# A change to a kernel

A Trainium2 kernel in raw Bass. Each change is traced through the code before it is run; then its result is given, and at the end why.

## The inputs

From the reference program:

~~~python
D_MODEL = 1024
BATCH = 1
SEQ = 128
DEPTH = 2
DEC_BATCH = 1
DEC_SEQ = 512
PAST_LEN = 128
GRID_W = 64
HEAD_DIM = 64
N_HEADS = 8
N_KV_HEADS = 2
ATTN_WIDTH = N_HEADS * HEAD_DIM
KV_WIDTH = N_KV_HEADS * HEAD_DIM
POOL_WIDTH = D_MODEL - ATTN_WIDTH
POOL_WINDOWS = (2, 4, 8, 16)
N_POOL_GROUPS = 4
POOL_GROUP_DIM = POOL_WIDTH // N_POOL_GROUPS
IN_WIDTH = ATTN_WIDTH + 2 * KV_WIDTH + POOL_WIDTH
D_FF = 2816
CONV_WIDTH = 3
Q_BLOCK = 128
ROPE_THETA = 10000.0
EPS = 1e-6
N_MOD = 6
kernel_name = 'hybrid_attn_pool_diffusion_trunk'
_drawn_inputs = setup_inputs
def setup_inputs(seed: int = 0) -> dict:
    key = jax.random.key(seed)
    ks = jax.random.split(key, 24)
    nrm = jax.random.normal
    f32 = jnp.float32
    d = D_MODEL
    return {
        'x_prompt': nrm(ks[0], (BATCH, SEQ, d), f32),
        'x_sample': nrm(ks[1], (DEC_BATCH, DEC_SEQ, d), f32),
        'cache_k': nrm(ks[2], (DEC_BATCH, DEPTH, PAST_LEN, N_KV_HEADS, HEAD_DIM), f32),
        'cache_v': nrm(ks[3], (DEC_BATCH, DEPTH, PAST_LEN, N_KV_HEADS, HEAD_DIM), f32),
        'c': nrm(ks[4], (DEC_BATCH, d), f32),
        'c_ctx': nrm(ks[5], (d,), f32),
        'w_mod': nrm(ks[6], (DEPTH, d, N_MOD * d), f32) * (0.5 * d ** -0.5),
        'b_mod': nrm(ks[7], (DEPTH, N_MOD * d), f32) * 0.01,
        'norm1_g': 1.0 + 0.05 * nrm(ks[8], (DEPTH, d), f32),
        'w_in': nrm(ks[9], (DEPTH, d, IN_WIDTH), f32) * d ** -0.5,
        'q_norm_g': 1.0 + 0.05 * nrm(ks[10], (DEPTH, HEAD_DIM), f32),
        'k_norm_g': 1.0 + 0.05 * nrm(ks[11], (DEPTH, HEAD_DIM), f32),
        'w_pool': nrm(ks[12], (DEPTH, N_POOL_GROUPS, POOL_GROUP_DIM, POOL_GROUP_DIM), f32) * POOL_GROUP_DIM ** -0.5,
        'pool_scale': 1.0 + 0.05 * nrm(ks[13], (DEPTH, POOL_WIDTH), f32),
        'w_out': nrm(ks[14], (DEPTH, d, d), f32) * d ** -0.5,
        'norm2_g': 1.0 + 0.05 * nrm(ks[15], (DEPTH, d), f32),
        'w_up': nrm(ks[16], (DEPTH, d, 2 * D_FF), f32) * d ** -0.5,
        'conv_w': nrm(ks[17], (DEPTH, CONV_WIDTH, 2 * D_FF), f32) * CONV_WIDTH ** -0.5,
        'conv_b': nrm(ks[18], (DEPTH, 2 * D_FF), f32) * 0.01,
        'w_down': nrm(ks[19], (DEPTH, D_FF, d), f32) * D_FF ** -0.5,
        'final_norm_g': 1.0 + 0.05 * nrm(ks[20], (d,), f32),
    }
def setup_inputs(seed=0):
    import zlib
    import numpy as np
    out = dict(_drawn_inputs(seed))
    spreads = {}
    factors = {'cache_k': 8.0,
     'cache_v': 6.665,
     'b_mod': 3.696,
     'q_norm_g': 8.0,
     'pool_scale': 3.926,
     'conv_b': 8.0}
    for name, (base, spread) in spreads.items():
        noise = np.random.default_rng([zlib.crc32(name.encode()), seed]).standard_normal(out[name].shape)
        drawn = base * np.exp(spread * noise) if base else spread * noise
        out[name] = __import__('jax').numpy.asarray(drawn.astype(out[name].dtype))
    for name, factor in factors.items():
        out[name] = (out[name] * factor).astype(out[name].dtype)
    return out
~~~

## The kernel

This version passes the check below. Parts that the changes do not touch are left out, as marked.

~~~python
from contextlib import ExitStack
import numpy as np
import concourse.bass as bass
from concourse import mybir
F32 = mybir.dt.float32
F32R = mybir.dt.float32r
ALU = mybir.AluOpType
ACT = mybir.ActivationFunctionType
AX_X = mybir.AxisListType.X
P = 128
HALF = P // 2
QUAD = 32
# ... lines 13 to 19 left out
def shape_constants(n_prompt, n_sample, head_dim):
    ident = np.eye(P, dtype=np.float32)
# ... lines 22 to 37 left out
    fold = np.tile(np.eye(QUAD), (P // QUAD, P // QUAD))
# ... lines 39 to 41 left out
def build(nc, x_prompt, x_sample, cache_k, cache_v, c, c_ctx, w_mod, b_mod, norm1_g, w_in,
          q_norm_g, k_norm_g, w_pool, pool_scale, w_out, norm2_g, w_up, conv_w, conv_b,
          w_down, final_norm_g, consts, y_prompt, y_sample, new_k, new_v):
    DEPTH, D, IN_WIDTH = w_in.shape
# ... lines 46 to 55 left out
    NK = D // P
# ... lines 57 to 61 left out
    N_MOD = 6
# ... lines 63 to 88 left out
        at = 0 if b == 1 else NH // 2
# ... lines 90 to 96 left out
    GROUP_END = {end: i for i, (end, _, _) in enumerate(GROUPS)}
    with ExitStack() as ctx:
        def sb(name, shape, dt=F32, at=ctx):
            return at.enter_context(nc.sbuf_tensor(name, shape, dt))
        def sem(name):
            return ctx.enter_context(nc.semaphore(name))
# ... lines 103 to 106 left out
        mod_raw = sb("mod_raw", [P, 2, D])
        mod_acc = sb("mod_acc", [P, 2, D])
        mod_part = sb("mod_part", [P, 2, D // QUAD])
        n_const = consts.shape[1]
        cst = sb("cst", [P, n_const])
        ident, head_ones, ones = (cst[:, i * P:(i + 1) * P] for i in range(3))
        cos, sin = (cst[:, 3 * P + i * TS:3 * P + (i + 1) * TS] for i in range(2))
        fold = cst[:, n_const - P:n_const]
        edge = cst[:, 3 * P + 2 * TS:n_const - P].rearrange("p (g s e c) -> p g s e c", g=NPOOL, s=2, e=2)
        vec = sb("vec", [P, DEPTH, 3, P])
        mod = sb("mod", [P, DEPTH, N_MOD, 2, NK])
        gain = sb("gain", [P, DEPTH, 2, 2, NK])
# ... lines 119 to 125 left out
        ssum = sb("ssum", [P, T])
        v_feat = sb("v_feat", [P, T])
        prob = [sq[:, 0, :], sq[:, 1, :], v_feat[:, :]]
        small = sb("small", [P, 3, 4])
# ... lines 130 to 137 stand in the diff
        XE_SCALAR, XE_VECTOR = [4, 6], [0, 1, 2, 3, 5, 7]
        with ExitStack() as inputs:
            in_hi = sb("in_hi", [P, NK, T], F32R, at=inputs)
            in_lo = sb("in_lo", [P, NK, T], F32R, at=inputs)
            with ExitStack() as own:
# ... lines 143 to 150 stand in the diff
            with ExitStack() as own:
                qk = sb("qk", [P, 3, T], at=own)
                k_rstd = sb("k_rstd", [P, T], at=own)
                keys = sb("keys", [P, T + PAST], at=own)
                q_st = sb("q_st", [P, NH, T], F32R, at=own)
                k_hi = sb("k_hi", [P, KV // HD, T + PAST], F32R, at=own)
                k_lo = sb("k_lo", [P, KV // HD, T + PAST], F32R, at=own)
                rope = sb("rope", [P, 2, TS], at=own)
                prob_t = sb("prob_t", [P, 2, T], at=own)
# ... lines 160 to 162 left out
                U_W = U_S + TS + PAD
                u = sb("u", [P, NPOOL, U_W], at=own)
                tree = sb("tree", [P, 2, U_W], at=own)
            prob_place = [prob_t[:, 0, :], prob_t[:, 1, :], tree[:, 0, 0:T], tree[:, 1, 0:T]]
            with ExitStack() as own:
                conv = sb("conv", [P, 2, T], at=own)
                act_hi = sb("act_hi", [P, FG, T], F32R, at=own)
                act_lo = sb("act_lo", [P, FG, T], F32R, at=own)
                silu_a = sb("silu_a", [P, T], at=own)
                w_own_up = [act_lo[:, :, :].rearrange("p g t -> p (g t)")[:, T + i * NK * P:T + (i + 1) * NK * P]
                            .rearrange("p (k n) -> p k n", k=NK) for i in range(6)]
        with ExitStack() as own:
            yout = sb("yout", [P, NT, D], at=own)
            yf = sb("yf", [P, 2, T], at=own)
        pair = [ctx.enter_context(nc.psum_tensor(f"pair{i}", [P, 2 * 512], F32)) for i in range(4)]
# ... lines 178 to 180 left out
        V_BMOD, V_CONVB, V_N1, V_N2, V_PS, V_QG, V_KG = (0, 0), (0, 48), (0, 92), (0, 100), (0, 108), (0, 112), (0, 113)
# ... lines 182 to 185 left out
        def v(L, place, i, n=1):
            return vec[:, L, place[0], ds(place[1] + i, n)]
        s_const, s_rows, s_x = sem("const_loaded"), sem("rows_loaded"), [sem(f"x_loaded{b}") for b in range(5)]
        s_crow = sem("cond_rows_loaded")
        s_vec_t, s_vec = sem("vec_transposed"), sem("vec_ready")
        s_cond, s_eps = sem("cond_ready"), sem("eps_ready")
# ... lines 192 to 198 stand in the diff
        s_lin, s_free = sem("lin_done"), sem("lin_free")
        s_gain, s_mfirst = sem("gain_ready"), sem("first_used")
        s_xsq = sem("x_squares_summed")
        s_mraw = [sem(f"mod_loaded{i}") for i in range(2)]
        s_macc, s_mred, s_mod = sem("mod_accumulated"), sem("mod_reduced"), sem("mod_ready")
# ... lines 204 to 224 left out
        s_first, s_const0 = [sem(f"first_loaded{i}") for i in range(8)], sem("ident_loaded")
# ... lines 226 to 241 left out
        def o_place(G):
            _, b, pairs = GROUPS[G]
            at = ((G // 2 + (1 if b == 0 else 0)) % 2) * 512
            src = pair[3][:, at:at + len(pairs) * P].rearrange("p (t c) -> p t c", t=len(pairs))
# ... lines 246 to 277 left out
        def _(sp):
            def load_w(n, s, src, nk):
                if not isinstance(n, int) or n >= 2:
                    sp.wait_ge(s_wlo, n - 1)
                sp.dma_start(w_raw[:, s, 0:nk, :], src).then_inc(s_raw[s], 16)
            def load_mod(C, k, s):
                if C is None:
                    return
                if not isinstance(k, int) or unit(C, k) >= 2:
# ... lines 287 to 303 stand in the diff
            def load_in(L, n):
                load_w(tile_in(L) + n, n % 2, w_in_v[L][:, :, IN_COLUMN[n]:IN_COLUMN[n] + P], NK)
            def load_out(L, m):
                load_w(tile_out(L) + m, m % 2, w_out_v[L][:, :, m * P:(m + 1) * P], NK)
            for i, src in enumerate((c_ctx, c.rearrange("a d -> (a d)"))):
                sp.dma_start(cond_rows[i * NK:(i + 1) * NK, :], src.rearrange("(r c) -> r c", c=P)).then_inc(s_crow, 16)
            sp.dma_start(ident, consts[:, 0:P]).then_inc(s_const0, 16)
            sp.dma_start(fold, consts[:, n_const - P:n_const]).then_inc(s_const0, 16)
# ... lines 312 to 321 stand in the diff
            load_second(0)
            load_second(1)
            for L in range(DEPTH):
                if L > 0:
                    sp.wait_ge(s_o, L * NU)
                sp.dma_start(past[:, 0, :], cache_k[0, L].rearrange("t h d -> t (h d)")).then_inc(s_past, 16)
                sp.dma_start(past[:, 1, :], cache_v[0, L].rearrange("t h d -> t (h d)")).then_inc(s_past, 16)
                sp.dma_start(wp[:, :, :], w_pool[L].rearrange("g c d -> c g d")).then_inc(s_wp, 16)
                for n in range(N_IN):
                    if n + 4 < N_IN:
                        load_in(L, n + 4)
# ... lines 333 to 336 left out
                if L == 0:
                    sp.wait_ge(s_second, NK)
# ... lines 339 to 357 left out
                for g in range(NG):
                    A, B, C = mlp_chunks(L, g)
# ... lines 360 to 387 left out
                    elif L + 1 < DEPTH:
                        for n in range(4):
                            load_in(L + 1, n)
            for i, b in enumerate(Y_VECTOR):
                sp.wait_ge(s_yn, i + 1)
                dst = y_prompt[0] if b == 0 else y_sample[0, (b - 1) * P:b * P, :]
                sp.dma_start(dst, yout[:, b, :]).then_inc(s_out, 16)
            sp.wait_ge(s_out, 16 * (NT + 2 * DEPTH))
        @block.gpsimd
        def _(pool):
# ... lines 398 to 405 left out
            def add_squares(i, m):
# ... lines 407 to 411 left out
                pool.tensor_tensor(ssum[:, :], ssum[:, :], sq_slot(m), ALU.add).then_inc(s_ss, 1)
            def sq_slot(m):
                return sq[:, m % 2, :]
            def add_halves(i):
                pool.wait_ge(s_ss, adds(i - 1) + NK - 2)
                pool.wait_ge(s_sqa, 2 * i - 1)
                pool.tensor_tensor(ssum[:, A_LO:A_HI], ssum[:, A_LO:A_HI], sq[:, 0, A_LO:A_HI], ALU.add).then_inc(s_ssa, 1)
                for m in range(NK - 2, NK if i % 2 == 1 else NK - 1):
                    pool.wait_ge(s_ss, adds(i - 1) + m)
                    pool.wait_ge(s_sq, (i - 1) * NK + m + 1)
                    pool.tensor_tensor(ssum[:, 0:EDGE], ssum[:, 0:EDGE], sq[:, m % 2, 0:EDGE], ALU.add).then_inc(s_ss, 1)
            pool.memset(cond_cols, 0.0).then_inc(s_c32z, 1)
            for L in range(DEPTH):
                if L > 0:
                    pool.wait_ge(s_lin, tile_in(L))
                else:
                    pool.wait_ge(s_mfirst, NK)
                    pool.wait_ge(s_sd, 1)
                    pool.wait_ge(s_xt, NK)
                    pool.wait_ge(s_vec, DEPTH)
                for at in (0, U_P + TP, U_S + TS):
                    pool.memset(u[:, :, at:at + PAD], 0.0).then_inc(s_upad, 1)
                done = L * sum(range(1, NPOOL + 1))
# ... lines 435 to 437 left out
                for g in range(NPOOL):
                    pool.wait_ge(s_u, 2 * (L * NPOOL + g + 1))
                    src, lo, hi = u[:, g, :], 0, U_W
                    for r in range(g + 1):
                        left, right = (1, 0) if r == 0 else (2 ** (r - 1), 2 ** (r - 1))
                        lo, hi = lo + left, hi - right
# ... lines 444 to 448 left out
                        pool.tensor_tensor(dst[:, lo:hi], src[:, lo - left:hi - left], src[:, lo + right:hi + right],
                                           ALU.add).then_inc(s_tstep, 1)
                        done += 1
                        src = dst
                    pool.wait_ge(s_tstep, done)
                    for s, (at, n) in enumerate(((U_P, TP), (U_S, TS))):
                        for e_, a0 in enumerate((at, at + n - PAD)):
                            pool.tensor_tensor(src[:, a0:a0 + PAD], src[:, a0:a0 + PAD], edge[:, g, s, e_, :],
                                               ALU.mult).then_inc(s_tree, 1)
                for e in range(NE):
# ... lines 459 to 463 left out
                    pool.tensor_tensor(rope[:, 1, :], rope[:, 0, :], sin, ALU.mult).then_inc(s_rp, 1)
                    pool.tensor_tensor(tgt, tgt, cos, ALU.mult).then_inc(s_rp, 1)
                    pool.wait_ge(s_rp, 2 * E + 2)
                    pool.tensor_tensor(tgt, tgt, rope[:, 1, :], ALU.add).then_inc(s_qk, 1)
# ... lines 468 to 471 left out
                for g in range(NG):
                    def gate(j, L=L, g=g):
# ... lines 474 to 476 left out
                        pool.tensor_tensor(silu_a[:, :], silu_a[:, :], conv[:, 1, :], ALU.mult).then_inc(s_act, 1)
# ... lines 478 to 489 left out
        def _(act_e):
            def hi(n, s, nk):
# ... lines 492 to 494 left out
                act_e.activation(w_hi[:, s, 0:nk, :], w_raw[:, s, 0:nk, :], ACT.Copy).then_inc(s_whi, 1)
            def slot_loads(n, s):
                return n // 2 + 1 if isinstance(n, int) else (n - s) // 2 + 1
            def hi_own(n):
                s = n % 2
                act_e.wait_ge(s_raw[s], 16 * slot_loads(n, s))
                act_e.activation(own_place(n)[0], w_raw[:, s, 0:NK, :], ACT.Copy).then_inc(s_whi, 1)
            def hi_at(base, i, s, nk):
                act_e.wait_ge(s_raw[s], 16 * (i + (base // 2 + 1)))
                act_e.wait_ge(s_lin, 2 * i + (base + s - 1))
                act_e.activation(w_hi[:, s, 0:nk, :], w_raw[:, s, 0:nk, :], ACT.Copy).then_inc(s_whi, 1)
# ... lines 506 to 520 left out
            def std_a(i):
                act_e.wait_ge(s_stata, i)
                act_e.activation(rtok[:, A_TILES[0]:NT], pair[3][:, A_TILES[0]:NT], ACT.Sqrt, bias=eps[:, 0:1],
                                 scale=1.0 / D).then_inc(s_sda, 1)
            def std_b(i):
                act_e.wait_ge(s_stat, i)
                act_e.activation(rtok[:, 0:A_TILES[0]], pair[3][:, 0:A_TILES[0]], ACT.Sqrt, bias=eps[:, 0:1],
                                 scale=1.0 / D).then_inc(s_sd, 1)
            def norm(i, L, which, n, upd, early, after):
# ... lines 530 to 536 left out
                act_e.wait_ge(s_mod, L * N_MOD + 3 * which + 1)
                for k in range(NK):
                    for ci, a, b in SEG_A:
                        act_e.wait_ge(s_nta, (i - 1) * NK + k + 1)
                        act_e.activation(in_hi[:, k, a:b], norm_t[:, k % 2, a:b], ACT.Identity,
                                         bias=mod[:, L, 3 * which, ci, k:k + 1]).then_inc(s_hhia, 1)
# ... lines 543 to 552 left out
                for k in range(NK):
                    for ci, a, b in SEG_B:
                        act_e.wait_ge(s_nt, 2 * (i * NK + k) + 1 + ci)
                        act_e.activation(in_hi[:, k, a:b], norm_t[:, k % 2, a:b], ACT.Identity,
                                         bias=mod[:, L, 3 * which, ci, k:k + 1]).then_inc(s_hhi, 1)
                if early:
                    act_e.wait_ge(s_raw[1], 16 * slot_loads(n + 5, 1))
                    act_e.wait_ge(s_lin, n + 2)
                    act_e.activation(w_hi[:, 1, 0:NK, :], w_raw[:, 1, 0:NK, :], ACT.Copy).then_inc(s_whi, 1)
            for src, at, n, t in ((b_mod, 0, 48, 0), (conv_b, 48, 44, 0), (norm1_g, 92, NK, 0), (norm2_g, 100, NK, 0),
                                  (pool_scale, 108, NPOOL, 0)):
                act_e.dma_start(rows[at:at + n, :, t, :], src.rearrange("l (r c) -> r l c", c=P)).then_inc(s_rows, 16)
            act_e.wait_ge(s_vec_t, 1)
            act_e.wait_ge(s_c32z, 1)
            act_e.activation(cond_cols[:, :, 0:2], pair[2][0:P, 0:2 * NK].rearrange("p (c k) -> p k c", c=2),
                             ACT.Silu).then_inc(s_c32, 1)
            act_e.activation(cond[:, :, :].rearrange("p a b -> p (a b)"), pair[2][0:P, 0:2 * NK], ACT.Silu).then_inc(s_cond, 1)
            for src, at in ((q_norm_g, 112), (k_norm_g, 113)):
                for i in range(2):
                    act_e.dma_start(rows[at:at + 1, :, 0, i * HD:(i + 1) * HD],
                                    src.rearrange("l (r c) -> r l c", r=1)).then_inc(s_rows, 16)
# ... lines 574 to 584 left out
            for k in XE_SCALAR:
                act_e.wait_ge(s_xt, k + 1)
                act_e.activation(x[:, k, :], pair[k % 2][:, 0:T], ACT.Copy).then_inc(s_xe, 1)
            act_e.wait_ge(s_eps, 2)
            act_e.wait_ge(s_xsq, NT)
            act_e.activation(rtok[:, :], rtok[:, :], ACT.Sqrt, bias=eps[:, 0:1], scale=1.0 / D).then_inc(s_sd, 1)
            for L in range(DEPTH):
                act_e.wait_ge(s_vec_t, L + 2)
                for t in range(3):
                    ins = act_e.activation(vec[:, L, t, 0:N_ROWS[t]], pair[L][:, t * P:t * P + N_ROWS[t]], ACT.Copy)
                ins.then_inc(s_vec, 1)
# ... lines 596 to 605 stand in the diff
                    act_e.wait_ge(s_h, 2 * (k - 1))
                for ci, a, b in SEG:
                    act_e.activation(sq[:, k % 2, a:b], xhat[:, k, a:b], ACT.Identity,
                                     scale=gain[:, 0, 0, ci, k:k + 1],
                                     bias=mod[:, 0, 0, ci, k:k + 1]).then_inc(s_nt, 1)
                act_e.wait_ge(s_nt, 2 * (k + 1))
                act_e.activation(in_hi[:, k, :], sq[:, k % 2, :], ACT.Copy).then_inc(s_hhi, 2)
            for L in range(DEPTH):
# ... lines 614 to 622 left out
                def q_hi(e, heads=(0, 1)):
                    act_e.wait_ge(s_qk, L * NE + e + 1)
                    for i in heads:
                        a = i * HALF
                        act_e.activation(q_st[a:a + HALF, 2 * (e - 1) + i, :], qk[a:a + HALF, e % 3, :],
                                         ACT.Copy).then_inc(s_qs_hi, 1)
                for n in range(N_IN):
                    N = tile_in(L) + n
                    if L == 0 and n == NK + 1:
                        act_e.wait_ge(s_second, NK)
                        act_e.activation(second_rows, pair[3][:, 512:1024], ACT.Copy).then_inc(s_srow, 1)
                    act_e.wait_ge(s_lin, N + 1)
                    e = e_of(n)
                    if e is not None:
# ... lines 637 to 639 left out
                        elif L > 0:
# ... lines 641 to 646 left out
                        if e == 0:
                            act_e.activation(qk[:, 0, :], lin[n % 2], ACT.Copy).then_inc(s_free, 1)
                        else:
                            act_e.activation(qk[:, e % 3, :], lin[n % 2], ACT.Copy, scale=v(L, V_QG, 0)).then_inc(s_free, 1)
                    elif n == IN_V:
                        act_e.activation(v_feat[:, :], lin[n % 2], ACT.Copy).then_inc(s_free, 1)
# ... lines 653 to 656 left out
                    if n == IN_Q + 1:
# ... lines 658 to 661 left out
                        act_e.activation(val[:, :, :], pair[2][:, 0:T].rearrange("p (t c) -> p t c", t=NT),
                                         ACT.Copy).then_inc(s_val, 1)
                        act_e.activation(keys[:, TP:TP + PAST], pair[2][:, T:T + P], ACT.Copy).then_inc(s_pk, 1)
# ... lines 665 to 668 left out
                        for g in range(KV // HD):
                            for a in (g * HALF, (1 - g) * HALF):
                                act_e.activation(k_hi[a:a + HALF, g, :], keys[g * HALF:(g + 1) * HALF, :],
                                                 ACT.Copy).then_inc(s_ks_hi, 1)
                    if n == IN_Q + 2:
                        act_e.wait_ge(s_kt, L + 1)
                        act_e.activation(k_out[:, :], pair[2][:, T:T + P], ACT.Copy).then_inc(s_kout, 1)
# ... lines 676 to 687 left out
                for i in range(NU + 4):
# ... lines 689 to 701 left out
                    if 2 <= i < NU + 2:
# ... lines 703 to 707 left out
                        act_e.activation(prob_place[j % 4][:, 0:nkeys], pair[2][:, 0:nkeys], ACT.Copy).then_inc(s_pte, 1)
                    if i - 4 in GROUP_END:
                        src, dst = o_place(GROUP_END[i - 4])
                        act_e.wait_ge(s_o, L * NU + i - 3)
                        act_e.activation(in_hi[dst], src, ACT.Copy).then_inc(s_ohi, 1)
# ... lines 713 to 768 left out
            def gained(m, a, b, upto, sem_):
                act_e.wait_ge(s_yt, upto)
                act_e.activation(yf[:, m % 2, a:b], x[:, m, a:b], ACT.Copy, scale=v(0, V_FIN, m)).then_inc(sem_, 1)
# ... lines 772 to 796 left out
        def _(dve):
# ... lines 798 to 801 left out
            def o_low(L, G):
                src, dst = o_place(G)
                dve.wait_ge(s_ohi, L * NO + G + 1)
                dve.tensor_tensor(in_lo[dst], src, in_hi[dst].bitcast(F32), ALU.subtract).then_inc(s_olo, 1)
            def lo(n, s, nk):
                dve.wait_ge(s_whi, n + 1)
                if isinstance(n, int) and n in OWN:
                    hi_, lo_ = own_place(n)
                    dve.tensor_tensor(lo_, w_raw[:, s, 0:nk, :], hi_.bitcast(F32), ALU.subtract).then_inc(s_wlo, 1)
                    return
                dve.tensor_tensor(w_lo[:, s, 0:nk, :], w_raw[:, s, 0:nk, :], w_hi[:, s, 0:nk, :].bitcast(F32),
                                  ALU.subtract).then_inc(s_wlo, 1)
# ... lines 814 to 818 left out
            def mod_unit_at(C, k, s, half, first, conds=(0, 1)):
# ... lines 820 to 824 left out
                for ci in conds:
                    if first:
                        dve.tensor_scalar(mod_acc[:, ci, :], mod_raw[:, s, :], cond[:, ci, 0:1], None,
                                          ALU.mult).then_inc(s_macc, 1)
                    else:
                        dve.wait_ge(s_macc, 2 * k + (2 * unit(C, 0) + ci - 1))
                        dve.scalar_tensor_tensor(out=mod_acc[:, ci, :], in0=mod_raw[:, s, :],
                                                 scalar=cond[:, ci, ds(k, 1)], in1=mod_acc[:, ci, :],
                                                 op0=ALU.mult, op1=ALU.add).then_inc(s_macc, 1)
# ... lines 834 to 842 left out
            def mod_finish(C):
                if C is None:
                    return
                L, ch = C // N_MOD, C % N_MOD
# ... lines 847 to 862 left out
                ins.then_inc(s_mod, 1)
                if ch % 3 == 1:
                    dve.wait_ge(s_mod, C + 1)
# ... lines 866 to 869 left out
                    ins.then_inc(s_gain, 1)
            def norm(i, L, which, n, res, C, early, after):
                def scaled(k, half):
                    for ci, a, b in SEG_A if half == 0 else SEG_B:
# ... lines 874 to 878 left out
                        dve.scalar_tensor_tensor(out=norm_t[:, k % 2, a:b], in0=x[:, k, a:b],
                                                 scalar=gain[:, L, which, ci, k:k + 1], in1=lin[3][:, a:b],
                                                 op0=ALU.mult, op1=ALU.mult).then_inc(s_nta if half == 0 else s_nt, 1)
                def low(k, half):
                    for ci, a, b in SEG_A if half == 0 else SEG_B:
# ... lines 884 to 887 left out
                        dve.scalar_tensor_tensor(out=in_lo[:, k, a:b], in0=norm_t[:, k % 2, a:b],
                                                 scalar=mod[:, L, 3 * which, ci, k:k + 1],
                                                 in1=in_hi[:, k, a:b].bitcast(F32),
                                                 op0=ALU.add, op1=ALU.subtract).then_inc(s_ha if half == 0 else s_h, 1)
# ... lines 892 to 900 left out
                dve.wait_ge(s_gain, 2 * L + which + 1)
# ... lines 902 to 930 left out
            def residual_a(i, s, L, ch, m):
                dve.wait_ge(s_lina, 2 * (i - 1) + s + 1)
                for ci, a, b in SEG_A:
                    ins = dve.scalar_tensor_tensor(out=x[:, m, a:b], in0=lin[s][:, a:b],
                                                   scalar=mod[:, L, ch, ci, m:m + 1], in1=x[:, m, a:b],
                                                   op0=ALU.mult, op1=ALU.add)
                ins.then_inc(s_xa, 1)
            def residual_b(N, s, L, ch, m):
                dve.wait_ge(s_lin, N + 1)
                for ci, a, b in SEG_B:
                    ins = dve.scalar_tensor_tensor(out=x[:, m, a:b], in0=lin[s][:, a:b],
                                                   scalar=mod[:, L, ch, ci, m:m + 1], in1=x[:, m, a:b],
                                                   op0=ALU.mult, op1=ALU.add)
                ins.then_inc(s_xupd, 1)
            def residual(N, s, L, ch, m):
                dve.wait_ge(s_lin, N + 1)
                for ci, a, b in SEG:
                    ins = dve.scalar_tensor_tensor(out=x[:, m, a:b], in0=lin[s][:, a:b],
                                                   scalar=mod[:, L, ch, ci, m:m + 1], in1=x[:, m, a:b],
                                                   op0=ALU.mult, op1=ALU.add)
# ... lines 951 to 958 left out
            for k in range(NK):
# ... lines 960 to 962 left out
                    dve.wait_ge(s_xe_dve, XE_VECTOR.index(k) + 1)
                dve.tensor_tensor(xhat[:, k, :], x[:, k, :], lin[3], ALU.mult).then_inc(s_xhat, 1)
            dve.wait_ge(s_vec, 1)
# ... lines 966 to 981 stand in the diff
                def k_norm():
                    dve.wait_ge(s_qsd, 2 * L + 1)
                    dve.reciprocal(k_rstd[:, :], k_rstd[:, :]).then_inc(s_qrs, 1)
                    dve.wait_ge(s_qrs, 2 * L + 1)
                    dve.wait_ge(s_free, L * (N_IN - NPOOL) + 1)
                    for d, a, b in ((keys[:, 0:TP], 0, TP), (keys[:, TP + PAST:], TP, T)):
                        ins = dve.scalar_tensor_tensor(out=d, in0=qk[:, 0, a:b], scalar=v(L, V_KG, 0),
                                                       in1=k_rstd[:, a:b], op0=ALU.mult, op1=ALU.mult)
                    ins.then_inc(s_kn, 1)
                    dve.wait_ge(s_kn, L + 1)
                def q_recip():
# ... lines 993 to 995 left out
                    dve.tensor_scalar(rq[:, 1, :], rq[:, 0, :], -1.0, None, ALU.mult).then_inc(s_nrq, 1)
# ... lines 997 to 1011 left out
                def window_end(g):
                    dve.wait_ge(s_tree, 4 * (L * NPOOL + g + 1))
                    for at, n in ((U_P, TP), (U_S, TS)):
                        ins = dve.scalar_tensor_tensor(out=u[:, g, at:at + n], in0=tree[:, g % 2, at:at + n],
                                                       scalar=1.0 / WINDOWS[g], in1=u[:, g, at:at + n],
                                                       op0=ALU.mult, op1=ALU.subtract)
# ... lines 1018 to 1023 left out
                for n in range(N_IN):
                    N = tile_in(L) + n
                    dve.wait_ge(s_lin, N + 1)
                    if n < NPOOL:
                        if n == 0:
                            dve.wait_ge(s_upad, 3 * (L + 1))
                        src = lin[2 if n == 2 else n % 2]
                        dve.tensor_copy(u[:, n, U_P:U_P + TP], src[:, 0:TP]).then_inc(s_u, 1)
                        dve.tensor_copy(u[:, n, U_S:U_S + TS], src[:, TP:T]).then_inc(s_u, 1)
# ... lines 1033 to 1040 left out
                    if n == IN_Q + 1:
                        for g in range(KV // HD):
                            for i, a in enumerate((g * HALF, (1 - g) * HALF)):
                                dve.wait_ge(s_ks_hi, (L * 2 + g) * 2 + 1)
                                own = slice(g * HALF, (g + 1) * HALF)
# ... lines 1046 to 1058 left out
                for i in range(NU + 1):
                    if i < NU:
# ... lines 1061 to 1063 left out
                        dve.tensor_reduce(small[:, i % 3, 3:4], lin[i % 2][:, 0:nkeys], AX_X, ALU.max).then_inc(s_max, 1)
# ... lines 1065 to 1071 left out
                    if i > 0:
# ... lines 1073 to 1077 left out
                        dve.tensor_scalar(prob[j][:, 0:nkeys], prob[j][:, 0:nkeys],
                                          small[:, j, 2:3], None, ALU.mult).then_inc(s_prob, 1)
# ... lines 1080 to 1086 left out
                for m in range(N_OUT - 2):
                    N = tile_out(L) + m
                    if m == 0:
                        dve.wait_ge(s_mod, L * N_MOD + 3)
# ... lines 1091 to 1098 left out
                for g in range(NG):
                    base = tile_up(L, g)
                    A, B, C = mlp_chunks(L, g)
                    def up_iter(j, nxt, nk, chunk=None, j0=0, L=L, g=g, base=base):
                        n = (L * NG + g) * FG + j
                        for s in range(2):
                            dve.wait_ge(s_ctr, 2 * n + s + 1)
                            tap = 4 * (2 * n + s)
                            for r, (t, sh) in enumerate(((0, -1), (2, 1))):
                                for ci, a, b in SEG:
# ... lines 1109 to 1111 left out
                                    ins = dve.scalar_tensor_tensor(
                                        out=conv[:, s, d0:d1], in0=up_result(g, j, s)[:, d0 + sh:d1 + sh],
                                        scalar=v(L, V_TAP[t], s * NF + g * FG + j), in1=conv[:, s, d0:d1],
                                        op0=ALU.mult, op1=ALU.add).then_inc(s_tap, 1)
# ... lines 1116 to 1136 left out
                    dve.wait_ge(s_mod, (L + 1) * N_MOD)
# ... lines 1138 to 1153 left out
            def scaled(b):
                dve.tensor_scalar(yout[:, b, 0:n_copied(b) * P], yout[:, b, 0:n_copied(b) * P], rtok[:, b:b + 1], None, ALU.mult)
                dve.tensor_scalar(yout[:, b, n_copied(b) * P:D], y_rest(b), rtok[:, b:b + 1], None, ALU.mult).then_inc(s_yn, 1)
# ... lines 1157 to 1177 left out
        def _(pe):
# ... lines 1179 to 1327 left out
            def mod_reduce(C):
# ... lines 1329 to 1331 left out
                pe.wait_ge(s_mod, C)
                pe.matmul(pair[2][:, MODP:MODP + 2 * D // QUAD], fold, mod_part[:, :, :].rearrange("p i b -> p (i b)"),
                          start=True, stop=True).then_inc(s_mred, 1)
            def keep_busy(n, dst=pair[2][:, 0:P]):
                for _ in range(n):
                    pe.matmul(dst, ident, ident, start=True, stop=True)
            def y_transpose(m):
# ... lines 1339 to 1341 left out
                for b in range(NT):
                    ins = pe.transpose(y_place(m)[:, b * P:(b + 1) * P], yf[:, m % 2, b * P:(b + 1) * P], ident)
                ins.then_inc(s_yt, 1)
            def y_transpose_a():
                pe.wait_ge(s_ya, 2)
                pe.wait_ge(s_ye, NK - 2)
                for b in A_TILES:
                    for m in (NK - 2, NK - 1):
                        ins = pe.transpose(y_rest(b)[:, m % 2 * P:(m % 2 + 1) * P], yf[:, m % 2, b * P:(b + 1) * P], ident)
                ins.then_inc(s_yta, 1)
            def y_transpose_b(m):
# ... lines 1353 to 1357 left out
                for b in B_TILES:
                    dst = pair[2][:, b * P:(b + 1) * P] if m == NK - 2 else y_rest(b)
                    ins = pe.transpose(dst, yf[:, m % 2, b * P:(b + 1) * P], ident)
                ins.then_inc(s_yt7, 1)
            y_hooks = {(0, 0): lambda: y_transpose(NK - 3), (0, 6): y_transpose_a, (1, 5): lambda: y_transpose_b(NK - 2)}
# ... lines 1363 to 1383 stand in the diff
                for j in range(4):
                    ins = pe.matmul(pair[3][j * QUAD:(j + 1) * QUAD, 512:1024], cond_cols[:, k, :],
                                    second_place[k % 2][:, j * 512:(j + 1) * 512], start=k == 0, stop=k == NK - 1)
# ... lines 1387 to 1389 left out
            pe.transpose(pair[2][:, 0:2 * NK], cond_rows[:, :], ident[0:2 * NK, 0:2 * NK]).then_inc(s_vec_t, 1)
# ... lines 1391 to 1397 left out
            for k in range(NK):
                if k >= 2:
                    x_emptied(k - 2)
                for b in range(NT):
                    if k == 0:
# ... lines 1403 to 1411 stand in the diff
                x_emptied(NK - 2 + L)
                for t in range(3):
# ... lines 1414 to 1422 stand in the diff
                    ins = product(lin[2], head_ones, sq[:, E % 2, :], True, True)
                else:
                    if E % NE == 1:
# ... lines 1426 to 1429 left out
                                        start=True, stop=True)
                ins.then_inc(s_qst, 1)
            for L in range(DEPTH):
# ... lines 1433 to 1442 stand in the diff
                else:
                    first_three(2 * L, tile_in(L), [(w_hi[:, s, :, :], w_lo[:, s, :, :]) for s in range(2)] + [w_third_in],
                                False)
                for n in range(3, N_IN):
# ... lines 1447 to 1457 left out
                    if L == 0 and n == NK + 1:
                        pe.wait_ge(s_srow, 1)
                        for t in range(4):
                            ins = pe.transpose(pair[3][:, 512 + t * P:512 + (t + 1) * P], second_rows[:, t * P:(t + 1) * P], ident)
                        ins.then_inc(s_st, 1)
                    if n == IN_Q:
# ... lines 1464 to 1466 left out
                        for b in range(NT):
                            pe.transpose(pair[2][:, b * P:(b + 1) * P], v_feat[:, b * P:(b + 1) * P], ident)
                        pe.transpose(pair[2][:, T:T + P], past[:, 0, :], ident).then_inc(s_vt, 1)
                    if n == IN_Q + 2:
                        pe.wait_ge(s_pk, L + 1)
                        pe.wait_ge(s_kn, L + 1)
                        pe.transpose(pair[2][:, T:T + P], keys[:, 0:P], ident).then_inc(s_kt, 1)
# ... lines 1474 to 1570 left out
                for g in range(NG):
                    base = tile_up(L, g)
                    A, B, C = mlp_chunks(L, g)
# ... lines 1574 to 1634 left out
~~~

## The check

Each version is built for the chip and then run in the instruction-level simulator with its race detector on. The run must end, and the outputs must be finite and agree with the reference within bounds. A version can fail by a data race, a semaphore race, a deadlock, NaN or inf, wrong values, a read of memory that it has not written, or a refusal by the build. The simulator fills memory that was never written with NaN and refuses most reads of bytes that still belong to an earlier tile.

## Change 1, to the kernel above

~~~diff
--- before.py
+++ after.py
@@ -130,8 +130,9 @@
         rtok = sb("rtok", [P, NT])
         rq = sb("rq", [P, 2, NQ * NT * 2])
         cond_cols = ssum[:, 0:NK * QUAD].rearrange("p (k r) -> p k r", k=NK)
-        first_rows = mod_acc[:, 1, 0:512].rearrange("p (s c) -> p s c", s=2)
+        first_rows = mod_acc[:, 1, :].rearrange("p (s c) -> p s c", s=2)
         first_gain = sb("first_gain", [P, NK])
+        first_sum = sb("first_sum", [P, 2, 4, 2])
         second_place = [t[:, :, :].rearrange("p s d -> p (s d)") for t in (mod_raw, mod_acc)]
         second_rows = mod_acc[:, 0, 0:512]
         Y_SCALAR, Y_VECTOR = [4, 1], [3, 0, 2]
@@ -143,8 +144,8 @@
                 xin = sb("xin", [P, NT, D], at=own)
                 rows = sb("rows", [P, DEPTH, 3, P], at=own)
                 cond_rows = sb("cond_rows", [2 * NK, P], at=own)
-                N_FIRST = 6
-                w_first = sb("w_first", [P, N_FIRST, 2, NK, P], at=own)
+                N_FIRST = 3
+                w_first = sb("w_first", [P, N_FIRST, 2, NK, 2 * P], at=own)
                 xhat = xin[:, :, :].rearrange("p b d -> p (b d)").rearrange("p (k t) -> p k t", k=NK)
             with ExitStack() as own:
                 norm_t = sb("norm_t", [P, 2, T], at=own)
@@ -192,7 +193,7 @@
         s_xt, s_xe, s_xe_dve = sem("x_transposed"), sem("x_evacuated"), sem("x_evacuated_by_vector")
         s_c32, s_c32z = sem("cond_columns_ready"), sem("cond_columns_cleared")
         s_frow, s_fcol, s_fmod = sem("first_rows_copied"), sem("first_columns_done"), sem("first_feature_ready")
-        s_fgain = sem("first_gain_ready")
+        s_fgain, s_fsum = sem("first_gain_ready"), sem("first_columns_summed")
         s_xhat = sem("x_scaled")
         s_raw = [sem(f"w_loaded{i}") for i in range(2)]
         s_whi, s_wlo = sem("w_hi_ready"), sem("w_lo_ready")
@@ -287,17 +288,19 @@
                     sp.wait_ge(s_macc, 2 * k + (2 * unit(C, 0) - 2))
                 L, ch = C // N_MOD, C % N_MOD
                 sp.dma_start(mod_raw[:, s, :], w_mod[L, ds(k * P, P), ch * D:(ch + 1) * D]).then_inc(s_mraw[s], 16)
-            def load_first(k):
-                if k >= N_FIRST:
-                    sp.wait_ge(s_mfirst, k - N_FIRST + 1)
-                for ch in range(2):
-                    src = w_mod[0][:, ch * D + k * P:ch * D + (k + 1) * P].rearrange("(i p) n -> p i n", p=P)
-                    sp.dma_start(w_first[:, k % N_FIRST, ch, :, :], src).then_inc(s_first[k], 16)
+            def load_first(f):
+                if f >= N_FIRST:
+                    sp.wait_ge(s_mfirst, f - N_FIRST + 1)
+                for h in range(2):
+                    for ch in range(2):
+                        src = w_mod[0][h * D // 2:(h + 1) * D // 2, ch * D + f * 2 * P:ch * D + (f + 1) * 2 * P]
+                        sp.dma_start(w_first[:, f % N_FIRST, ch, h * NK // 2:(h + 1) * NK // 2, :],
+                                     src.rearrange("(i p) n -> p i n", p=P)).then_inc(s_first[2 * f + h], 16)
             def load_second(k):
                 if k == 0:
                     sp.wait_ge(s_xsq, NT)
                 elif k == 1:
-                    sp.wait_ge(s_fcol, NK)
+                    sp.wait_ge(s_fcol, NK // 2)
                 else:
                     sp.wait_ge(s_second, k - 1)
                 sp.dma_start(second_place[k % 2], w_mod[0, k * P:(k + 1) * P, 2 * D:4 * D]).then_inc(s_sld[k % 2], 16)
@@ -312,10 +315,11 @@
             for b in range(NT):
                 src = x_prompt[0] if b == 0 else x_sample[0, (b - 1) * P:b * P, :]
                 sp.dma_start(xin[:, b, :], src).then_inc(s_x[b], 16)
-            for k in range(NK):
-                load_first(k)
-                if 1 <= k <= 2:
-                    load_in(0, k - 1)
+            load_first(0)
+            for n in range(2):
+                load_in(0, n)
+            for f in range(1, NK // 2):
+                load_first(f)
             for n in range(2, 4):
                 load_in(0, n)
             sp.dma_start(cst[:, P:n_const - P], consts[:, P:n_const - P]).then_inc(s_const, 16)
@@ -596,10 +600,12 @@
             for n in range(2):
                 hi(n, n, NK)
             for k in range(NK):
-                act_e.wait_ge(s_mfirst, k + 1)
-                if k >= 2:
-                    act_e.wait_ge(s_fcol, k - 1)
-                act_e.activation(first_rows[:, k % 2, :], pair[2][:, k % 2 * 512:k % 2 * 512 + 2 * P], ACT.Copy).then_inc(s_frow, 1)
+                if k % 2 == 0:
+                    f = k // 2
+                    act_e.wait_ge(s_mfirst, f + 1)
+                    if f >= 2:
+                        act_e.wait_ge(s_fcol, f - 1)
+                    act_e.activation(first_rows[:, f % 2, :], pair[2][:, f % 2 * 512:(f % 2 + 1) * 512], ACT.Copy).then_inc(s_frow, 1)
                 act_e.wait_ge(*((s_fmod, k + 1) if k < NK - 1 else (s_gain, 1)))
                 act_e.wait_ge(s_xhat, k + 1)
                 if k >= 2:
@@ -966,16 +972,21 @@
             dve.scalar_tensor_tensor(out=first_gain[:, :], in0=v(0, V_BMOD, NK, NK), scalar=1.0, in1=v(0, V_N1, 0, NK),
                                      op0=ALU.add, op1=ALU.mult).then_inc(s_fgain, 1)
             dve.wait_ge(s_fgain, 1)
+            for n in range(2):
+                lo(n, n, NK)
             for k in range(NK):
-                dve.wait_ge(s_fcol, k + 1)
-                at = k % 2 * 512 + 2 * P
-                ins = dve.tensor_scalar(mod[:, 0, 0, :, k], pair[2][:, at:at + 2], v(0, V_BMOD, k), None, ALU.add)
-                if k == NK - 1:
-                    ins.then_inc(s_mod, 2)
-                dve.tensor_scalar(gain[:, 0, 0, :, k], pair[2][:, at + 2:at + 4], v(0, V_N1, k), first_gain[:, k:k + 1],
-                                  ALU.mult, ALU.add).then_inc(*((s_fmod, 1) if k < NK - 1 else (s_gain, 1)))
-                if k < 2:
-                    lo(k, k, NK)
+                if k % 2 == 0:
+                    f = k // 2
+                    dve.wait_ge(s_fcol, f + 1)
+                    part = pair[2][:, f % 2 * 512:(f % 2 + 1) * 512].rearrange("p (t j r) -> p t r j", t=4, j=4)
+                    dve.tensor_reduce(first_sum[:, f % 2, :, :], part[:, :, 0:2, :], AX_X, ALU.add).then_inc(s_fsum, 1)
+                    dve.wait_ge(s_fsum, f + 1)
+                    for m in (k, k + 1):
+                        ins = dve.tensor_scalar(mod[:, 0, 0, :, m], first_sum[:, f % 2, m % 2, :], v(0, V_BMOD, m), None, ALU.add)
+                        if m == NK - 1:
+                            ins.then_inc(s_mod, 2)
+                        dve.tensor_scalar(gain[:, 0, 0, :, m], first_sum[:, f % 2, 2 + m % 2, :], v(0, V_N1, m),
+                                          first_gain[:, m:m + 1], ALU.mult, ALU.add)                           .then_inc(*((s_fmod, 1) if m < NK - 1 else (s_gain, 1)))
                 dve.wait_ge(s_hhi, 2 * (k + 1))
                 dve.tensor_tensor(in_lo[:, k, :], sq[:, k % 2, :], in_hi[:, k, :].bitcast(F32), ALU.subtract).then_inc(s_h, 2)
             for L in range(DEPTH):
@@ -1363,21 +1374,22 @@
             def h_wait(i):
                 return (lambda k: pe.wait_ge(s_hhi, 2 * (i * NK + k + 1)),
                         lambda k: pe.wait_ge(s_h, 2 * (i * NK + k + 1)))
-            def first_sums(k):
-                pe.wait_ge(s_first[k], 16 * 2)
-                if k >= 2:
-                    pe.wait_ge(s_fmod, k - 1)
-                for i in range(NK):
-                    j = i % 4
-                    ins = pe.matmul(pair[2][j * QUAD:(j + 1) * QUAD, k % 2 * 512:k % 2 * 512 + 2 * P].rearrange("p (c n) -> p c n", c=2),
-                                    cond_cols[:, i, :], w_first[:, k % N_FIRST, :, i, :], start=i < 4, stop=i >= 4)
-                ins.then_inc(s_mfirst, 1)
-            def first_columns(k):
-                pe.wait_ge(s_frow, k + 1)
-                at = k % 2 * 512 + 2 * P
-                for ch in range(2):
-                    ins = pe.matmul(pair[2][:, at + 2 * ch:at + 2 * ch + 2], first_rows[:, k % 2, ch * P:(ch + 1) * P], fold[:, 0:2],
-                                    start=True, stop=True)
+            def first_bank(f):
+                return pair[2][:, f % 2 * 512:(f % 2 + 1) * 512]
+            def first_sums(f, h):
+                pe.wait_ge(s_first[2 * f + h], 16 * 2)
+                if f >= 2 and h == 0:
+                    pe.wait_ge(s_fsum, f - 1)
+                for i in range(4):
+                    ins = pe.matmul(first_bank(f)[i * QUAD:(i + 1) * QUAD, :].rearrange("p (c n) -> p c n", c=2),
+                                    cond_cols[:, 4 * h + i, :], w_first[:, f % N_FIRST, :, 4 * h + i, :],
+                                    start=h == 0, stop=h == 1)
+                if h == 1:
+                    ins.then_inc(s_mfirst, 1)
+            def first_columns(f):
+                pe.wait_ge(s_frow, f + 1)
+                for t in range(4):
+                    ins = pe.transpose(first_bank(f)[:, t * P:(t + 1) * P], first_rows[:, f % 2, t * P:(t + 1) * P], ident)
                 ins.then_inc(s_fcol, 1)
             def mod_second(k):
                 pe.wait_ge(s_sld[k % 2], 16 * (k // 2 + 1))
@@ -1403,9 +1415,9 @@
                         pe.wait_ge(s_x[b], 16)
                     ins = pe.transpose(pair[k % 2][:, b * P:(b + 1) * P], xin[:, b, k * P:(k + 1) * P], ident)
                 ins.then_inc(s_xt, 1)
+            first_sums(0, 0)
             pe.wait_ge(s_rstd, 1)
             spread_tiles(range(NT)).then_inc(s_bc, 1)
-            first_sums(0)
             N_ROW_DMAS = 5 + 4 + 3 + DEPTH
             pe.wait_ge(s_rows, 16 * N_ROW_DMAS)
             for L in range(DEPTH):
@@ -1414,9 +1426,8 @@
                     ins = pe.transpose(pair[L][:, t * P:t * P + N_ROWS[t]], rows[0:N_ROWS[t], L, t, :],
                                        ident[0:N_ROWS[t], 0:N_ROWS[t]])
                 ins.then_inc(s_vec_t, 1)
+            first_sums(0, 1)
             first_columns(0)
-            first_sums(1)
-            first_columns(1)
             def q_stat(E):
                 pe.wait_ge(s_qsq, E + 1)
                 if E % NE == 0:
@@ -1433,10 +1444,15 @@
                 if L == 0:
                     pe.wait_ge(s_vec, DEPTH)
                     def first_ahead(k):
-                        if k >= 1 and k + 1 < NK:
-                            first_columns(k + 1)
-                        if k + 2 < NK:
-                            first_sums(k + 2)
+                        if k == 2:
+                            first_sums(1, 0)
+                            first_sums(1, 1)
+                            first_columns(1)
+                        elif k == 3 or k == 5:
+                            first_sums((k + 1) // 2, 0)
+                        elif k == 4 or k == 6:
+                            first_sums(k // 2, 1)
+                            first_columns(k // 2)
                     linear_pair(tile_in(L), NK, in_hi, in_lo, *h_wait(2 * L), first_ahead)
                     linear_third(tile_in(L) + 2, NK, in_hi, in_lo, lin[2])
                     mod_second(0)
~~~

### Trace

1. The hunks in order.
 - Hunk 130: `first_rows` grows to all of `mod_acc[:, 1, :]`, viewed [P, 2, 512]. New `first_sum` is [P, 2, 4, 2].
 - Hunk 143: `N_FIRST` goes from 6 to 3, and `w_first` becomes [P, 3, 2, 8, 256].
 - Hunk 192: new semaphore `s_fsum`.
 - Hunk 287: `load_first(f)` has four DMAs per f, on `s_first[2f+h]`. `load_second(1)` waits for `s_fcol` at `NK // 2`.
 - Hunk 312: SP order is load_first(0), load_in 0 and 1, then load_first 1 to 3.
 - Hunk 596: ScalarE copies a full bank of 512 columns for even k.
 - Hunk 966: VectorE does `lo` for 0 and 1 first, then a `tensor_reduce` into `first_sum`, then mod and gain for two features.
 - Hunk 1363: `first_sums(f, h)` and `first_columns(f)` by transposes, `s_mfirst` incremented only when h is 1.
 - Hunks 1403 and 1414: `first_sums(0, 0)` moves before the `s_rstd` wait; `(0, 1)` and `first_columns(0)` follow the row transposes.
 - Hunk 1433: a new `first_ahead` schedule.

2. Space. The old `w_first` took 6·2·8·128·4 = 49152 bytes per partition; the new one takes 3·2·8·256·4 = 49152. `first_sum` adds 64 bytes. `first_rows` needs 2·512 floats, and `mod_acc[:, 1, :]` has D = 1024. The shapes agree.

3. The loads. For f=3, h=1, ch=1 the source rows are 512:1024 and the columns 1024+768 to 1024+1024, so 256 wide. The destination is slot 0, chunks 4:8, [P, 4, 256], and the source rearranged with p=128 is [128, 4, 256]. Each `s_first` entry gets 2·16 = 32, and PE waits for `16 * 2`. The indices 2f+h run 0 to 7, inside the eight semaphores. Slot reuse happens only at f=3, which waits for `s_mfirst` >= 1, raised by the last matmul of `first_sums(0, 1)`. The Trainium skill says matmuls complete in program order, so slot 0 is free by then.

4. PSUM flags in `first_sums`. Each i writes its own quadrant i·32 of one bank, with start at h=0 and stop at h=1. Does a start in quadrant 1 clear the bits of quadrant 0? The Trainium skill's PSUM page makes the zero region the bank times the quadrants written, so it does not. For f=0, `spread_tiles` and the row transposes come between the halves. The printed row transposes go to `pair[0]` and `pair[1]`; the body of `spread_tiles` is left out, though its result appears to be `lin[3]`. No printed line touches bank 0 of `pair[2]` between the halves.

5. Early issue of `first_sums(0, 0)`: can it overwrite `pair[2][:, 0:16]` while ScalarE still reads it for `cond`? ScalarE does both Silu reads before its copy of x tile 4. The PE loop at k=6 calls `x_emptied(4)`, and ScalarE is strict FIFO. The body of `x_emptied` is left out, but by its name and `s_xe` it waits for that copy. The same chain covers `cond_cols`.

6. Bank reuse. Bank f%2 is written by sums, read by ScalarE (`s_frow`), written by transposes after `pe.wait_ge(s_frow, f + 1)`, and read by VectorE after `s_fcol` >= f+1. For f=2, h=0 PE waits for `s_fsum` >= 1, which is the reduce of f=0. For f=3 it waits for 2. `first_rows` slot 0 is rewritten at f=2 after `s_fcol` >= 1. All of these close.

7. Values. The transposed column t·128 + j·32 + r holds quadrant j, condition r, for block t. The view `"p (t j r) -> p t r j"` has r=32; taking 0:2 and reducing over j gives [P, 4, 2]. Blocks 0 and 1 are shift features 2f and 2f+1, blocks 2 and 3 are scale. The code reads `m % 2` and `2 + m % 2`, which matches. `s_fsum` separates the reduce from its readers. VectorE may read PSUM, and only one operand is there.

8. `s_fmod` gets seven increments (m = 0 to 6), and ScalarE waits for k+1 up to 7, then for `s_gain` >= 1. `s_fcol` reaches 4, and `load_second(1)` waits for `NK // 2` = 4. The early `lo` needs only `s_whi` 1 and 2, issued by ScalarE before its loop.

9. `first_ahead`. At k=2 it makes f=1, needed for feature 2. Is the hook called before or after PE waits for feature k? That body of `linear_pair` is left out. Before the wait, f=1 arrives in time; after it, PE would stand on feature 2 for ever. The printed lines do not settle it.

10. Every printed consumer of `s_mfirst` against its new total. The calls with h=1 are (0,1) before the layer loop, (1,1) at k=2, (2,1) at k=4 and (3,1) at k=6: four increments, so the final value is 4.
 - SP `load_first(3)` waits for 1, which is met.
 - ScalarE waits for f+1, at most 4, which is met.
 - GpSimd, in the branch for L = 0, has `pool.wait_ge(s_mfirst, NK)`, with NK = 1024/128 = 8. The old code had eight `first_sums` calls of one increment each. The hunk headers go from old line 312 to old line 596 with the offset carried unchanged (+4), so no hunk edits this line.
 Could another line add the missing four? The old count was exactly NK, and the old waits of k+1 and `k - N_FIRST + 1` assume one increment per `first_sums` and nothing else before them. No printed line adds any.

11. What hangs. GpSimd stops at `s_mfirst` >= 8 with the value at 4. The memsets of `u` that raise `s_upad` follow that wait. VectorE at n == 0 of layer 0 does `dve.wait_ge(s_upad, 3 * (L + 1))`, that is 3, and never gets it. It then never copies `u`, so nothing raises `s_u`. Later tiles need VectorE, so PE, ScalarE and SP stop too, and SP's final wait for `s_out` is never met.

12. Does anything fail sooner? Steps 3 to 8 show ordered accesses and legal shapes. The pool wait guarded the reuse of `w_first` bytes by `u`; being too strong, it blocks rather than races. The open point in step 9 would also be a hang. The forecast is a deadlock, certain on every schedule: GpSimd waits for eight first-use increments where four are made.

Verdict before the run: it deadlocks (chance of passing: 3 in 100).

### Result

The version deadlocked.

~~~text
DeadlockException: Deadlock detected!
simulate(): machine quiescent with 52 timeline(s) still parked — deadlock:
  core 0 I-1284: parked on SemWait { wait: SyncWait { sync_type: semaphore, id: 127, ant_name: Some("lin_done"), wait_mode: sem_ge_imm, wait_value: Some(3), wait_reg: None }, receive_overhead_ns: 4 }
  core 0 I-2974: parked on SemWait { wait: SyncWait { sync_type: semaphore, id: 189, ant_name: Some("pads_cleared"), wait_mode: sem_ge_imm, wait_value: Some(3), wait_reg: None }, receive_overhead_ns: 7 }
  core 0 I-6332: parked on SemWait { wait: SyncWait { sync_type: semaphore, id: 126, ant_name: Some("w_lo_ready"), wait_mode: sem_ge_imm, wait_value: Some(3), wait_reg: None }, receive_overhead_ns: 29 }
[cut]
~~~

## Trying a fix

Step 10 found it. `pads_cleared` parked at 3 is VectorE's `s_upad` wait from step 11, whose memsets stand behind GpSimd's `s_mfirst` wait for 8 against four increments. `lin_done` and `w_lo_ready`, both at 3, likely follow from it. The message is cut before GpSimd's own line.

~~~diff
--- before.py
+++ after.py
@@ -430,5 +430,5 @@
                     pool.wait_ge(s_lin, tile_in(L))
                 else:
-                    pool.wait_ge(s_mfirst, NK)
+                    pool.wait_ge(s_mfirst, NK // 2)
                     pool.wait_ge(s_sd, 1)
                     pool.wait_ge(s_xt, NK)
~~~

The wait now equals the four increments, and the fourth comes from the last matmul that reads `w_first`, so the memsets of `u` still follow every read. VectorE reached its `s_upad` wait, so the feature loop had ended and the hook order left open in step 9 did not hang. No space or count is added. The remaining risk is a wrong value or race in later code that the hang hid. Chance of passing: 88 in 100.

The patched version passed the check.

The run confirms that this wait was the fault the check met, and the check met no second one behind it; the patched version was not run on a chip. The patch cures the fault: the memsets of `u` still follow the last read of `w_first`, and nothing of the change is given up. The printed code shows no other wait to mend.

## Why change 1 failed

A wait for more than the highest count that a semaphore ever reaches never ends. The rule comes from the code. Before the change, each feature's `first_sums(k)` made one increment, so the total equalled NK and GpSimd's wait was met exactly; its code lies outside every hunk.

A chip would hang too (not run), since the Trainium skill's page on debugging hangs lists unsatisfiable semaphore waits as a cause.

The trace in hindsight. The forecast was right, and by the true cause. Step 10 decided it by counting; step 11 named the wait of VectorE that the message shows. Both hold.

Step 9 left a second possible hang open, because the body of `linear_pair` is left out. The first result already spoke against it, and the patched version keeps the schedule of `first_ahead` unchanged and passes. Steps 4 and 5 rested partly on the unseen bodies of `spread_tiles` and `x_emptied`; the pass agrees with both.

To carry over. When a change batches work so that a semaphore is incremented fewer times, recount its final value and compare it with every wait on it, including waits on engines whose code the diff does not touch.
